# A change to a kernel

A Trainium2 kernel in raw Bass. Each change is traced through the code before it is run; then its result is given, and at the end why.

## The inputs

From the reference program:

~~~python
D_MODEL = 1024
BATCH = 1
SEQ = 256
DEPTH = 1
CHUNK = 64
Q_BLOCK = 128
DA_HEADS = 8
DA_HEAD_DIM = 64
SB_HEADS = 16
SB_HEAD_DIM = 64
DA_QK = DA_HEADS * DA_HEAD_DIM
DA_V = DA_HEADS * 2 * DA_HEAD_DIM
SB_W = SB_HEADS * SB_HEAD_DIM
IN_SIZES = (DA_QK, DA_QK, DA_QK, DA_QK, DA_V, SB_W, SB_W, SB_W, D_MODEL, D_MODEL)
IN_COLS = sum(IN_SIZES)
N_EXPERTS = 32
TOP_K = 4
D_EXPERT = D_MODEL
SWIGLU_LIMIT = 7.0
SWIGLU_ALPHA = 1.702
EXPERT_BLOCK = 256
EPS = 1e-6
kernel_name = "hybrid_diffattn_stickbreak_moe_adaln"
_drawn_inputs = setup_inputs
def setup_inputs(seed: int = 0) -> dict:
    key = jax.random.key(seed)
    ks = jax.random.split(key, 24)
    f32 = jnp.float32
    D, E, F = D_MODEL, N_EXPERTS, D_EXPERT
    nrm = lambda k, shape, s: jax.random.normal(k, shape, f32) * s
    return {
        "x": nrm(ks[0], (BATCH, SEQ, D), 1.0),
        "c": nrm(ks[1], (BATCH, D), 1.0),
        "w_ada": nrm(ks[2], (DEPTH, D, 6 * D), 0.5 * D ** -0.5),
        "b_ada": nrm(ks[3], (DEPTH, 6 * D), 0.02),
        "norm1_g": 1.0 + nrm(ks[4], (DEPTH, D), 0.02),
        "w_in": nrm(ks[5], (DEPTH, D, IN_COLS), D ** -0.5),
        "lam_q1": nrm(ks[6], (DEPTH, DA_HEAD_DIM), 0.1),
        "lam_k1": nrm(ks[7], (DEPTH, DA_HEAD_DIM), 0.1),
        "lam_q2": nrm(ks[8], (DEPTH, DA_HEAD_DIM), 0.1),
        "lam_k2": nrm(ks[9], (DEPTH, DA_HEAD_DIM), 0.1),
        "subln_g": 1.0 + nrm(ks[10], (DEPTH, 2 * DA_HEAD_DIM), 0.02),
        "w_pa": nrm(ks[11], (DEPTH, DA_V, D), DA_V ** -0.5),
        "w_pb": nrm(ks[12], (DEPTH, SB_W, D), SB_W ** -0.5),
        "w_o": nrm(ks[13], (DEPTH, D, D), D ** -0.5),
        "norm2_g": 1.0 + nrm(ks[14], (DEPTH, D), 0.02),
        "router_w": nrm(ks[15], (DEPTH, D, E), D ** -0.5),
        "router_b": nrm(ks[16], (DEPTH, E), 0.01),
        "w_gu": nrm(ks[17], (DEPTH, E, D, 2 * F), D ** -0.5),
        "b_gu": nrm(ks[18], (DEPTH, E, 2 * F), 0.02),
        "w_down": nrm(ks[19], (DEPTH, E, F, D), F ** -0.5),
        "b_down": nrm(ks[20], (DEPTH, E, D), 0.02),
        "final_g": 1.0 + nrm(ks[21], (D,), 0.02),
    }
def setup_inputs(seed=0):
    import zlib
    import numpy as np
    out = dict(_drawn_inputs(seed))
    spreads = {}
    factors = {'norm1_g': 3.512,
     'lam_q1': 4.032,
     'lam_k2': 8.0,
     'subln_g': 10.862,
     'b_gu': 8.0,
     'b_down': 34.804,
     'final_g': 20.578,
     'norm2_g': 3.26,
     'router_b': 4.493}
    for name, (base, spread) in spreads.items():
        noise = np.random.default_rng([zlib.crc32(name.encode()), seed]).standard_normal(out[name].shape)
        drawn = base * np.exp(spread * noise) if base else spread * noise
        out[name] = __import__('jax').numpy.asarray(drawn.astype(out[name].dtype))
    for name, factor in factors.items():
        out[name] = (out[name] * factor).astype(out[name].dtype)
    return out
~~~

## The kernel

This version passes the check below. Parts that the changes do not touch are left out, as marked.

~~~python
import math
from contextlib import ExitStack
import concourse.bass as bass
import numpy as np
from concourse import mybir
F32 = mybir.dt.float32
I32 = mybir.dt.int32
ALU = mybir.AluOpType
ACT = mybir.ActivationFunctionType
AX = mybir.AxisListType
P = 128
D = 1024
T = 256
KT = D // P
TT = T // P
DH = 64
DAH, SBH = 8, 16
CHUNKMASK = 64
NE, TOPK = 32, 4
EPS = 1e-6
LAM_INIT = 0.8 - 0.6 * math.exp(-0.3 * 0)
FAR = 1e30
LIMIT, ALPHA = 7.0, 1.702
CW = 512
ADA = 12
ADA_COLS = 2048
ADA_PARTS = 3
GROUPS = ([("in", g) for g in range(4)]
          + [(w, g) for g in range(4, 12) for w in ("in", "ada")] + [("in", g) for g in range(12, 16)]
          + [(w, half) for w in ("pa", "pb", "o") for half in range(2)])
POS = {group: n for n, group in enumerate(GROUPS)}
FILL = {group: n for n, group in enumerate(group for group in GROUPS if group[0] != "ada")}
VALUES = (4, 5, 10, 11)
CAP = 64
FCAP = 32
FURTHER_BLOCKS = (T - CAP) // FCAP
PAIRS = NE // 2
TOGETHER = NE // 2
R_C, R_N1, R_N2, R_ADA, R_SUB, R_LQ, R_LK, R_END = 0, 8, 16, 24, 72, 73, 74, 75
M_SH1, M_SC1, M_G1, M_SH2, M_SC2, M_G2 = (8 * n for n in range(6))
class Order:
    def __init__(self, engine, sem):
        self.engine, self.sem, self.base, self.steps = engine, sem, 0, 0
    def then(self, instruction):
        instruction.then_inc(self.sem, 1)
        self.steps += 1
        self.engine.wait_ge(self.sem, self.base + self.steps)
    def start_at(self, base):
        self.base, self.steps = base, 0
def build(nc, x, c, w_ada, b_ada, norm1_g, w_in, lam_q1, lam_k1, lam_q2, lam_k2, subln_g, w_pa, w_pb, w_o,
          norm2_g, router_w, router_b, w_gu, b_gu, w_down, b_down, final_g, out):
    ctx = ExitStack()
    with ctx:
        def sb(name, shape, dt=F32):
            return ctx.enter_context(nc.sbuf_tensor(name, shape, dt))
        def sem(name):
            return ctx.enter_context(nc.semaphore(name))
        gu_ring = sb("gu_ring", [P, 16, 2048])
        down_ring = sb("down_ring", [P, 4, 2048])
        qkT = down_ring[:, :, :].rearrange("p s n -> p (s n)").rearrange("p (i b t) -> p i b t", i=2, b=16)
        v_sb = gu_ring[:, 8:10, :].rearrange("p i (t n) -> p i t n", t=TT)
        hT = gu_ring[:, 10, :].rearrange("p (k t) -> p k t", k=KT)
# ... lines 63 to 73 left out
        scratch = sb("scratch", [P, 5120])
        at = [0]
        def part(n):
            at[0] += n
            assert at[0] <= 5120
            return scratch[:, at[0] - n:at[0]]
        da_s = part(4 * 384).rearrange("p (b m n) -> p b m n", b=2, m=2)
        sb_t = part(2 * 384).rearrange("p (b n) -> p b n", b=2)
        rows = (scratch[:, at[0]:at[0] + CW], scratch[:, at[0] - 768:at[0] - 768 + CW], scratch[:, 0:CW])
        ada_sum = scratch[:, at[0]:at[0] + ADA_COLS]
        sb_l = part(3 * 384).rearrange("p (b n) -> p b n", b=3)
        sb_a = part(3 * 384).rearrange("p (b n) -> p b n", b=3)
        dist = part(384)
        c_cols = sb_t[:, 0, 0:256].rearrange("p (k m) -> p k m", k=KT)
        x1T = scratch[:, 0:2048].rearrange("p (k t) -> p k t", k=KT)
        shifted = scratch[:, 0:KT * NE].rearrange("p (k e) -> p k e", k=KT)
        tmp = scratch[:, 2048:3072].rearrange("p (b n) -> p b n", b=2)
        at[0] = 0
# ... lines 92 to 103 left out
        ones = sb("ones", [P, P])
        before = sb("before", [P, P])
# ... lines 106 to 111 left out
        vec = sb("vec", [P, R_END])
        bgu = sb("bgu", [P, NE, 16])
        mod = sb("mod", [P, 48])
        a1 = sb("a1", [P, KT])
# ... lines 116 to 134 left out
        first_of = ident[:, 0:P:32]
# ... lines 136 to 139 left out
        bank = [ctx.enter_context(nc.psum_tensor(f"bank{n}", [P, 512], F32)) for n in range(8)]
        slot_in = [sem(f"slot_in{n}") for n in range(16)]
        down_in = [sem(f"down_in{n}") for n in range(2)]
        ada_in = [sem(f"ada_in{n}") for n in range(KT)]
# ... lines 144 to 147 left out
        router_in = sem("router_in")
        bdown_in = sem("bdown_in")
        fg_in = sem("fg_in")
        out_done = sem("out_done")
        filled = sem("filled")
        ada_first = sem("ada_first")
        rows_ready = sem("rows_ready")
        cols_done = sem("cols_done")
        ada_read = sem("ada_read")
        ada_summed = sem("ada_summed")
        sigmoid_ready = sem("sigmoid_ready")
        gu_used = sem("gu_used")
        down_used = sem("down_used")
# ... lines 161 to 172 left out
        mod_ready = sem("mod_ready")
        emptied = sem("emptied")
# ... lines 175 to 257 left out
        act_own, dve_own = sem("act_own"), sem("dve_own")
        def group_slots(group):
            s = (2 * group + 4) % 8
            return s, s + 1
        def group_chunk(group, h):
            return gu_ring[:, group_slots(group)[h], :].rearrange("p (k n) -> p k n", n=CW)
        def wait_group(eng, group, h):
            chunk = 2 * group + h
            eng.wait_ge(slot_in[group_slots(group)[h]], (chunk // 8 + 1) * 16)
        USES = [7] * 4 + [8] * 4 + [0] * 8
        def ada_chunk(kt):
            return down_ring[:, kt, :] if kt < 4 else gu_ring[:, 7 + kt, :]
        def further_passes(eng, expert, one_pass):
            count = eng.value_load(passes[0:1, 0, bass.ds(expert, 1)], min_val=0, max_val=FURTHER_BLOCKS)
            with eng.If(count > 0):
                before_it = eng.value_load(passes[0:1, 1, bass.ds(expert, 1)], min_val=0, max_val=T * TOPK // FCAP)
                with eng.Fori(0, FURTHER_BLOCKS) as b:
                    with eng.If(count > b):
                        one_pass(b, before_it + b)
        def turn_gate(half):
            return 24 + half + max(0, half - 3)
        def turn_oaT(n):
            return 28 + 2 * n
        def turn_pa(half):
            return 36 + half + (2 if half >= 2 else 0)
        def turn_g1b(n):
            return 38 + n
        TURN_G2B = 42
        EMPTIED_HT = KT
        block = ctx.enter_context(nc.Block())
        @block.sync
        def _(sp):
            for rows_, src in ((slice(R_C, R_N1), c[0, :].rearrange("(r f) -> r f", f=P)),
# ... lines 291 to 293 left out
                               (slice(R_SUB, R_LQ), subln_g[0:1, :])):
                sp.dma_start(xn[rows_, 0, 0:P], src).then_inc(small_in, 16)
            def load_gu(expert, half, j):
                first = 8 * half + 2 * j
                sp.dma_start(gu_ring[:, first:first + 2, :].rearrange("p r n -> p (r n)"),
                             w_gu[0, bass.ds(expert, 1), j * 2 * P:(j + 1) * 2 * P, :]
                             .rearrange("a (p r) n -> p (a r n)", r=2)).then_inc(slot_in[first], 16)
            def load_down(expert, a):
                sp.dma_start(down_ring[:, 2 * a:2 * a + 2, :].rearrange("p s n -> p (s n)"),
                             w_down[0, bass.ds(expert, 1), a * 4 * P:(a + 1) * 4 * P, :]
                             .rearrange("a (p r) n -> p (a r n)", r=4)).then_inc(down_in[a], 16)
            for kt in range(KT):
                sp.dma_start(ada_chunk(kt), w_ada[0, kt * P:(kt + 1) * P, 0:ADA_COLS]).then_inc(ada_in[kt], 16)
            weights = {"in": w_in, "pa": w_pa, "pb": w_pb, "o": w_o}
            for n, (w, g) in enumerate(GROUPS):
                if n == len(GROUPS) - 1:
                    sp.wait_ge(sbpv_done, SBH)
                    for half in range(2):
                        sp.dma_start(y_sb[64 * half:64 * half + NE, :], b_down[0, :, half * 512:(half + 1) * 512]
                                     ).then_inc(bdown_in, 16)
                    for a in range(2):
                        load_down(0, a)
                    load_gu(1, 1, 0)
                if n >= 4:
                    former = GROUPS[n - 4]
                    if former[0] == "ada":
                        sp.wait_ge(ada_read, 2 * (former[1] - 4) + 2)
                    else:
                        sp.wait_ge(filled, 2 * FILL[former] + 2)
                if n == 4:
                    sp.dma_start(bgu_rows, b_gu[0, :, :].rearrange("e (x f) -> (e x) f", f=4 * P)).then_inc(bgu_in, 16)
                    sp.dma_start(rw_sb[:].rearrange("p (j r) e -> p j (r e)", r=2),
                                 router_w[0, :, :].rearrange("(j p r) e -> p j (r e)", p=P, r=2)).then_inc(router_in, 16)
                    sp.dma_start(rb_sb[:], router_b[0:1, :]).then_inc(router_in, 16)
                for h in range(2):
                    slot = group_slots(n)[h]
                    if w == "ada":
                        kt, cols = 2 * (g % 4) + h, slice(g // 4 * ADA_COLS, (g // 4 + 1) * ADA_COLS)
                        sp.dma_start(gu_ring[:, slot, :], w_ada[0, kt * P:(kt + 1) * P, cols]).then_inc(slot_in[slot], 16)
                    else:
                        sp.dma_start(group_chunk(n, h), weights[w][0, h * 512:(h + 1) * 512, g * CW:(g + 1) * CW]
                                     .rearrange("(k p) n -> p k n", p=P)).then_inc(slot_in[slot], 16)
            for j in range(4):
                if j == 2:
                    sp.wait_ge(merged_ready, 4)
                    for pair in (2, 3):
                        load_gu(1, 1, pair)
                if j < 3:
                    sp.wait_ge(filled, 2 * (len(FILL) - 3 + j))
                else:
                    sp.wait_ge(mixed_done, 4)
                load_gu(0, 0, j)
            sp.wait_ge(x1_ready, 4)
            sp.wait_ge(g2b_done, 1)
            load_gu(1, 1, 1)
            def load_item_gu(item, half):
                for j in range(4):
                    sp.wait_ge(gu_used, item * 8 + (2 * j - 14))
                    load_gu(item, half, j)
            def load_item_down(item):
                for a in range(2):
                    sp.wait_ge(down_used, item * 2 + (a - 1))
                    load_down(item, a)
            load_item_gu(2, 0)
# ... lines 358 to 366 left out
            with sp.Fori(TOGETHER // 2 + 1, PAIRS) as n:
                for half in range(2):
                    load_item_gu(n * 2 + half, half)
                    load_item_down(n * 2 + half)
            sp.wait_ge(taken_done, NE + 1)
            sp.dma_start(fgb, final_g.partition_broadcast(P)).then_inc(fg_in, 16)
            for tt in range(TT):
# ... lines 374 to 379 left out
            def tri(m, fill, keep_when, base, step, channel):
                return nc.gpsimd.affine_select(out=m, in_=m, compare_op=keep_when, fill=fill, base=base,
                                               pattern=[[step, P]], channel_multiplier=channel)
# ... lines 383 to 398 left out
            def causal(m):
                v = m.rearrange("p (a n) -> p a n", a=3)[:, 0:3:2, :]
                return nc.gpsimd.affine_select(out=v, in_=v, compare_op=ALU.is_gt, fill=0.0, base=0,
                                               pattern=[[0, 2], [1, P]], channel_multiplier=-1)
# ... lines 403 to 410 left out
        def _(act):
            own = Order(act, act_own)
            A = nc.scalar.activation
# ... lines 414 to 424 left out
            act.wait_ge(ms_ready, 1)
            A(stat[:, 4:6], stat[:, 2:4], ACT.Sqrt).then_inc(root_ready, 1)
            act.wait_ge(lam_done, 1)
            for n in range(2):
                A(lam[:, n:n + 1], bank[(7, 4)[n]][:, 256:257], ACT.Exp).then_inc(lam_exp, 1)
            def copy_rows(part_):
                if part_ == 0:
                    act.wait_ge(ada_first, 1)
                else:
                    act.wait_ge(ada_summed, part_)
                A(rows[part_], bank[5][:, :], ACT.Copy).then_inc(rows_ready, 1)
            copy_rows(0)
            act.wait_ge(xT_done, 4)
            act.wait_ge(mod_ready, 1)
            for kt in range(KT):
                A(hT[:, kt, :], bank[kt // 2][:, (kt % 2) * T:(kt % 2 + 1) * T], ACT.Identity,
                  scale=a1[:, kt:kt + 1], bias=mod[:, M_SH1 + kt:M_SH1 + kt + 1]).then_inc(emptied, 1)
            def empty(g, h, turn):
                act.wait_ge(filled, 2 * FILL["in", g] + h + 1)
                branch, n = g // 6, g % 6
                src, scale = bank[turn % 2][:, :], 1.0
                if g >= 12:
                    b = 4 * (g % 2) + 2 * h
                    dst = gateT[:, (g - 12) // 2, b:b + 2, :].rearrange("p k t -> p (k t)")
                elif g in VALUES:
                    dst = v_sb[:, branch, h, (n - 4) * CW:(n - 3) * CW]
                else:
                    dst = qkT[:, branch, 4 * n + 2 * h:4 * n + 2 * h + 2, :].rearrange("p b t -> p (b t)")
                    scale = DH ** -0.5 if n < 2 else 1.0
                A(dst, src, ACT.Copy, scale=scale).then_inc(emptied, 1)
            def differential(s):
                if s < DAH:
# ... lines 457 to 463 left out
                if s >= 2:
                    h = s - 2
                    act.wait_ge(wT_done, h + 1)
                    if h >= 2:
                        act.wait_ge(pv_done, h - 1)
                    A(da_wT[:, h % 2, :], bank[6][:, 0:384], ACT.Copy).then_inc(wT_ready, 1)
            for g in range(12):
                for h in range(2):
# ... lines 472 to 481 left out
            def weigh(h):
                act.wait_ge(logw_done, h + 1)
                if h >= 3:
                    act.wait_ge(sbpv_done, h - 2)
                A(sb_a[:, h % 3, :], bank[2 + h % 4][:, 0:384], ACT.Exp).then_inc(sbw_ready, 1)
            def log_part(h):
                act.wait_ge(absz_ready, h + 1)
                own.then(A(sb_t[:, h % 2, :], sb_t[:, h % 2, :], ACT.Exp))
                A(sb_t[:, h % 2, :], sb_t[:, h % 2, :], ACT.Ln, bias=1.0).then_inc(ln_ready, 1)
# ... lines 491 to 531 left out
            def copy_back(item):
                act.wait_ge(back_done, item + 2)
                A(back[:], bank[5][:, 0:T], ACT.Copy).then_inc(back_ready, 1)
            def copy_taken(item):
                act.wait_ge(taken_done, item + 1)
                A(x_raw, bank[4][:, :], ACT.Copy).then_inc(xraw_ready, 1)
            def expert(item):
                act.wait_ge(g_done, item + 1)
                A(g_raw, bank[0][:, :], ACT.Copy).then_inc(raw_ready, 1)
                act.wait_ge(gu_used, item * 8 + 8)
                A(u_raw, bank[1][:, :], ACT.Copy).then_inc(raw_ready, 1)
                act.wait_ge(gmin_ready, item + 1)
                A(sig, g_sb, ACT.Sigmoid, scale=ALPHA).then_inc(sig_ready, 1)
                copy_back(item)
                copy_taken(item + 1)
            def further(b, k):
                act.wait_ge(f_taken, k + 1)
                A(x_raw[:, 0:2 * P], bank[4][:, 0:2 * P], ACT.Copy).then_inc(f_xraw, 1)
                act.wait_ge(f_back_done, k + 1)
                A(f_back, bank[5][:, 0:T], ACT.Copy).then_inc(f_back_ready, 1)
                act.wait_ge(f_gu_done, k + 1)
                A(g_raw, bank[0][:, :], ACT.Copy).then_inc(f_raw, 1)
                act.wait_ge(f_gmin, k + 1)
                A(sig[:, :, :, 0:FCAP], g_sb[:, :, :, 0:FCAP], ACT.Sigmoid, scale=ALPHA).then_inc(f_sig, 1)
# ... lines 556 to 570 left out
        def _(dve):
            own = Order(dve, dve_own)
            V = nc.vector
            def root_mean(n, tiles_done):
                dve.wait_ge(sq_done, 2 * tiles_done)
                V.tensor_scalar(stat[:, 2:4], stat[:, 0:2], 1.0 / D, EPS, ALU.mult, ALU.add).then_inc(ms_ready, 1)
                dve.wait_ge(root_ready, n)
                own.then(V.reciprocal(stat[:, 6:8], stat[:, 4:6]))
            dve.wait_ge(vecT_done, 1)
            V.tensor_copy(vec[:], bank[7][:, 0:R_END]).then_inc(vec_ready, 1)
            dve.wait_ge(vec_ready, 1)
            V.tensor_tensor(lam[:, 3:4], vec[:, R_LQ:R_LQ + 1], vec[:, R_LK:R_LK + 1], ALU.mult).then_inc(vec_ready, 1)
            V.tensor_scalar(nsub[:], vec[:, R_SUB:R_SUB + 1], 1.0 - LAM_INIT, None, ALU.mult).then_inc(vec_ready, 1)
            dve.wait_ge(pairsT_done, 1)
            by_pairs = bank[5][:, 0:24].rearrange("p (r n) -> p r n", r=2)
            V.tensor_copy(vec[:, R_N2:R_N2 + KT].rearrange("p (j r) -> p r j", r=2), by_pairs[:, :, 0:4])
            own.then(V.tensor_copy(vec[:, R_ADA + M_SH2:R_ADA + M_G2].rearrange("p (j r) -> p r j", r=2),
                                   by_pairs[:, :, 4:12]))
            V.tensor_copy(c_cols, vec[:, R_C:R_C + KT].unsqueeze(2).to_broadcast([P, KT, 32])).then_inc(vec_ready, 1)
            root_mean(1, 1)
            dve.wait_ge(vecT_done, 1)
# ... lines 592 to 596 left out
            own.then(V.tensor_tensor(lam[:, 2:3], lam[:, 1:2], lam[:, 0:1], ALU.subtract))
            own.then(V.tensor_scalar(lam[:, 2:3], lam[:, 2:3], -LAM_INIT, None, ALU.add))
            dve.wait_ge(consts, 4)
            own.then(V.scalar_tensor_tensor(dist[:], dist[:], -1.0, dist[:], op0=ALU.mult, op1=ALU.max))
            V.memset(dist[0:64, 64:128], FAR)
            own.then(V.memset(dist[0:64, 128 + 192:384], FAR))
            dve.wait_ge(cols_done, 1)
            own.then(V.tensor_tensor(mod[:, 0:16], bank[7][:, 0:16], vec[:, R_ADA:R_ADA + 16], ALU.add))
            V.scalar_tensor_tensor(a1[:], mod[:, M_SC1:M_SC1 + 8], 1.0, vec[:, R_N1:R_N1 + 8],
                                   op0=ALU.add, op1=ALU.mult).then_inc(mod_ready, 1)
            dve.wait_ge(bgu_done, 1)
            V.tensor_copy(bgu[:].rearrange("p e (x j) -> p j e x", j=4),
                          bank[6][:, :].rearrange("p (j e x) -> p j e x", j=4, x=4)).then_inc(vec_ready, 1)
            def ada_products(g):
                if g == 8:
                    dve.wait_ge(ada_summed, 1)
                for h in range(2):
                    kt, group = 2 * (g % 4) + h, POS["ada", g]
                    wait_group(dve, group, h)
                    chunk, c_col = gu_ring[:, group_slots(group)[h], :], vec[:, R_C + kt:R_C + kt + 1]
                    if kt == 0:
                        last = V.tensor_scalar(ada_sum, chunk, c_col, None, ALU.mult)
                    else:
                        dve.wait_ge(ada_read, 2 * (g - 4) + h)
                        last = V.scalar_tensor_tensor(ada_sum, chunk, c_col, ada_sum, op0=ALU.mult, op1=ALU.add)
                    last.then_inc(ada_read, 1)
            ada_products(4)
            ada_products(5)
            SPAN = [slice(0, 128), slice(128, 384)]
            for s in range(DAH + 3):
                if s < DAH:
                    b = s % 2
                    for m in range(2):
# ... lines 630 to 636 left out
                        for t in range(TT):
                            V.tensor_reduce(smax[:, b, 2 * m + t:2 * m + t + 1], da_s[:, b, m, SPAN[t]], AX.X,
                                            ALU.max, negate=True).then_inc(max_ready, 1)
                if 1 <= s <= DAH:
                    h, b = s - 1, (s - 1) % 2
# ... lines 642 to 673 left out
            def minus_abs(h):
                z, l = bank[2 + h % 4][:, 0:384], sb_l[:, h % 3, :]
                dve.wait_ge(z_done, h + 1)
                if h >= 3:
                    dve.wait_ge(logw_done, h - 2)
                own.then(V.tensor_scalar(l, z, 0.0, None, ALU.max))
                V.scalar_tensor_tensor(sb_t[:, h % 2, :], l, -2.0, z, op0=ALU.mult, op1=ALU.add
                                       ).then_inc(absz_ready, 1)
            def softplus(h):
                dve.wait_ge(ln_ready, h + 1)
                V.tensor_tensor(sb_l[:, h % 3, :], sb_l[:, h % 3, :], sb_t[:, h % 2, :], ALU.add
                                ).then_inc(splus_ready, 1)
            dve.wait_ge(ada_summed, 2)
            dve.wait_ge(root_ready, 2)
            own.then(V.reciprocal(osq[:], osq[:]))
            V.tensor_tensor(oav, oav, osq[:].unsqueeze(2).to_broadcast([P, 16, P]), ALU.mult).then_inc(oa_ready, 1)
            for pair in range(SBH // 2 + 2):
                if pair < SBH // 2:
                    if pair:
                        dve.wait_ge(splus_ready, 2 * pair)
                    for h in (2 * pair, 2 * pair + 1):
                        minus_abs(h)
                    for h in (2 * pair, 2 * pair + 1):
                        softplus(h)
                if pair == 0:
                    dve.wait_ge(cols_done, ADA_PARTS)
                    own.then(V.tensor_tensor(mod[:, 16:48], bank[7][:, 16:48], vec[:, R_ADA + 16:R_ADA + 48], ALU.add))
                    V.scalar_tensor_tensor(a2[:], mod[:, M_SC2:M_SC2 + 8], 1.0, vec[:, R_N2:R_N2 + 8],
                                           op0=ALU.add, op1=ALU.mult).then_inc(mod_ready, 1)
                if pair == SBH // 2:
                    dve.wait_ge(filled, 2 * FILL["in", 15] + 2)
                    for kt in range(KT):
                        V.tensor_scalar(g1diag[:, kt, :], ident[:], mod[:, M_G1 + kt:M_G1 + kt + 1], None, ALU.mult
# ... lines 707 to 714 left out
            dve.wait_ge(router_in, 32)
            def over_experts(columns):
                return columns.unsqueeze(2).to_broadcast([P, KT, NE])
            own.then(V.tensor_tensor(shifted, rw_sb[:], over_experts(mod[:, M_SH2:M_SH2 + KT]), ALU.mult))
# ... lines 719 to 722 left out
            for half in range(2):
                dve.wait_ge(emptied, EMPTIED_HT + turn_pa(2 * half + 1) + 1)
                own.then(V.tensor_tensor(mergedT[:, 4 * half:4 * half + 4, :], mergedT[:, 4 * half:4 * half + 4, :],
                                         gateT[:, 0, 4 * half:4 * half + 4, :], ALU.mult))
            for n in range(4):
                blk = slice(2 * n, 2 * n + 2)
                dst = mergedT[:, blk, :].rearrange("p k t -> p (k t)")
                dve.wait_ge(filled, 2 * FILL["pb", 0] + n + 1)
                own.then(V.tensor_tensor(tmp[:, n % 2, :], bank[2 + n][:, :],
                                         gateT[:, 1, blk, :].rearrange("p k t -> p (k t)"), ALU.mult))
                V.tensor_tensor(dst, dst, tmp[:, n % 2, :], ALU.add).then_inc(merged_ready, 1)
            dve.wait_ge(merged_ready, 4)
            dve.wait_ge(shift_done, 1)
# ... lines 736 to 754 left out
            def add_mixed(n):
                tt, cols = n // 2, slice((n % 2) * 512, (n % 2 + 1) * 512)
                dve.wait_ge(mixed_done, n + 1)
                if n >= 2:
                    dve.wait_ge(x1_ready, n - 1)
                own.then(V.tensor_tensor(tmp[:, n % 2, :], bank[(0, 1, 6, 7)[n]][:, :], g1b[:, cols], ALU.mult))
                V.tensor_tensor(xres[:, tt, cols], xres[:, tt, cols], tmp[:, n % 2, :], ALU.add).then_inc(x1_ready, 1)
            def rank(tt):
                dve.wait_ge(rank_done, tt + 1)
                own.then(V.scalar_tensor_tensor(r1[:, tt, 0:NE], bank[2 + tt][:, 0:NE], 1.0, sel[:, tt, :],
                                                op0=ALU.add, op1=ALU.mult))
            def pick_first(tt):
                return V.tensor_scalar(onehot[:, tt, :], iota[:], r1[:, tt, 0:1], None, ALU.is_equal)
# ... lines 768 to 802 left out
            def pick(item):
                for tt in range(TT):
                    last = V.tensor_scalar(onehot[:, tt, :], iota[:], r1[:, tt, bass.ds(item, 1)], None, ALU.is_equal)
                    if tt == 0:
                        own.then(last)
                last.then_inc(onehot_ready, 1)
            def take(item):
                dve.wait_ge(takenT_done, item + 1)
                own.then(V.tensor_tensor(xT, blocks(6), wide(a2[:, :]), ALU.mult))
                V.tensor_tensor(xT, xT, wide(mod[:, M_SH2:M_SH2 + 8]), ALU.add).then_inc(xTe_ready, 1)
            def blocks(b):
                return bank[b][:, :].rearrange("p (j a s) -> p j a s", j=4, a=2)
            def wide(t):
                return t.rearrange("p (a j) -> p j a", a=2).unsqueeze(3).to_broadcast([P, 4, 2, CAP])
# ... lines 817 to 823 left out
            def add_given(item):
                for n in range(4):
                    tt, half = n // 2, n % 2
                    cols = slice(half * 512, (half + 1) * 512)
                    dve.wait_ge(given_done, item * 4 + (n + 5))
                    V.tensor_tensor(xres[:, tt, cols], xres[:, tt, cols], bank[4 + n][:, :], ALU.add
                                    ).then_inc(given_added, 1)
# ... lines 831 to 856 left out
            FURTHER = 1 + 1 + 1 + 1 + 1
# ... lines 858 to 862 left out
                def by_rows(t):
                    return t.rearrange("p (a j) -> p j a", a=2).unsqueeze(3).to_broadcast([P, 4, 2, FCAP])
                def by_quarters(t):
                    return t.rearrange("p (q c) -> p c q", c=2).unsqueeze(3).to_broadcast([P, 2, 4, FCAP])
# ... lines 867 to 900 left out
            PER = 3 + 1 + 1 + 2 + 1 + 1
# ... lines 902 to 921 left out
        def _(pe):
            M = nc.tensor.matmul
# ... lines 924 to 937 left out
                for tt in range(TT):
                    last = nc.tensor.transpose(bank[kt // 2][:, (kt % 2) * T + tt * P:(kt % 2) * T + (tt + 1) * P],
                                               xn[:, tt, kt * P:(kt + 1) * P], ident[:])
                if kt % 2:
                    last.then_inc(xT_done, 1)
            def ada_products(kt, chunk):
                for q in range(4):
                    last = M(bank[5][32 * q:32 * q + 32, :], c_cols[:, kt, :], chunk[:, q * CW:(q + 1) * CW],
                             start=kt == 0, stop=kt == KT - 1, skip_group_check=True)
                return last
            def ada_rows(part_):
                pe.wait_ge(rows_ready, part_)
                pe.wait_ge(ada_read, 8 * part_)
                for q in range(4):
                    last = M(bank[5][32 * q:32 * q + 32, :], ones[:, 0:32], ada_sum[:, q * CW:(q + 1) * CW],
                             start=True, stop=True, skip_group_check=True)
                last.then_inc(ada_summed, 1)
            def ada_columns(part_):
                pe.wait_ge(rows_ready, part_ + 1)
                for q in (0, 2):
                    in_pairs = 4 * part_ + q in (M_SH2 // 4, M_SC2 // 4)
                    for blk in range(4):
                        cols = slice(16 * part_ + 4 * q + blk, 16 * part_ + 4 * q + blk + 5, 4)
                        first = 2 * P * (blk // 2) + blk % 2
                        block_rows = rows[part_][:, first:first + 2 * P - 1:2] if in_pairs else rows[part_][:, blk * P:(blk + 1) * P]
                        last = M(bank[7][:, cols], block_rows, first_of[:, q:q + 2], start=True, stop=True)
                last.then_inc(cols_done, 1)
            pe.wait_ge(vec_ready, 4)
            pe.wait_ge(lam_exp, 2)
            for kt in range(KT):
                pe.wait_ge(ada_in[kt], 16)
                last = ada_products(kt, ada_chunk(kt))
            last.then_inc(ada_first, 1)
            ada_columns(0)
            def take_turn(turn):
                pe.wait_ge(emptied, EMPTIED_HT + max(0, turn - 1))
                return bank[turn % 2]
            def project(g, h, b, turn):
                group = POS["in", g]
                dst = bank[turn % 2]
                if b == 0:
                    if turn:
                        take_turn(turn)
                    for n in range(2):
                        wait_group(pe, group, n)
                if g in VALUES:
                    for kt in range(KT) if b == 0 else ():
                        last = M(dst[:, :], hT[:, kt, h * P:(h + 1) * P], group_chunk(group, kt // 4)[:, kt % 4, :],
                                 start=kt == 0, stop=kt == KT - 1)
                        if kt == KT - 1:
                            last.then_inc(filled, 1)
                    return
                cols = slice((2 * h + b) * P, (2 * h + b + 1) * P)
                for kt in range(KT):
                    if turn == 0 and b == 0:
                        pe.wait_ge(emptied, max(2, kt + 1))
                    last = M(dst[:, b * T:(b + 1) * T], group_chunk(group, kt // 4)[:, kt % 4, cols],
                             hT[:, kt, :], start=kt == 0, stop=kt == KT - 1)
                if b:
                    last.then_inc(filled, 1)
            def differential(s):
                if s < DAH:
# ... lines 1000 to 1002 left out
                    for m in range(2):
# ... lines 1004 to 1006 left out
                        M(dst[:, 0:128], q[:, 0:P], k[:, 0:P], start=True, stop=True)
                        M(dst[:, 128:384], q[:, P:T], k, start=True, stop=True).then_inc(scores_done, 1)
                if 2 <= s < DAH + 2:
                    h = s - 2
# ... lines 1011 to 1016 left out
                if s >= 3:
# ... lines 1018 to 1020 left out
                        pe.wait_ge(pv_read, h)
                    dst, wt = bank[4], da_wT[:, h % 2, :]
                    cols = slice(h * P, (h + 1) * P)
                    M(dst[:, 0:128], wt[:, 0:P], v_sb[:, 0, 0, cols], start=True, stop=True)
                    M(dst[:, 128:256], wt[:, P:2 * P], v_sb[:, 0, 0, cols], start=True, stop=False)
                    M(dst[:, 128:256], wt[:, 2 * P:3 * P], v_sb[:, 0, 1, cols], start=False, stop=True).then_inc(pv_done, 1)
            for g in range(12):
                for h in range(2):
                    for b in range(2):
                        project(g, h, b, 2 * g + h)
                    s = 2 * (g - 6) + h
                    if 0 <= s < DAH + 3:
                        differential(s)
# ... lines 1034 to 1042 left out
            def heads_z(pair):
                if pair == 0:
                    pe.wait_ge(scores_ready, 2 * DAH)
                if pair == 1:
                    pe.wait_ge(pv_read, DAH)
                    pe.wait_ge(rows_ready, ADA_PARTS)
                if pair >= 2:
                    pe.wait_ge(sbw_ready, 2 * pair - 2)
# ... lines 1051 to 1060 left out
            def heads_log(pair):
                for h in (2 * pair, 2 * pair + 1):
                    z, l = bank[2 + h % 4], sb_l[:, h % 3, :]
                    pe.wait_ge(splus_masked, h + 1)
                    M(z[:, 0:384], neg_tri, l, start=False, stop=False, skip_group_check=True)
                    M(z[:, 128:256], neg_ones, l[:, 256:384], start=False, stop=True, skip_group_check=True
                      ).then_inc(logw_done, 1)
            def heads_values(pair):
                pe.wait_ge(sbw_masked, 2 * pair + 2)
                if pair == 0:
                    pe.wait_ge(wT_ready, DAH)
                if pair == 1:
                    pe.wait_ge(mod_ready, 2)
                if pair >= 2:
                    pe.wait_ge(obT_ready, pair - 1)
                for n in range(2):
                    for i in range(2):
                        h = 2 * pair + i
                        dst = bank[6 + pair % 2][64 * i:64 * i + 64, :]
# ... lines 1080 to 1083 left out
                        else:
                            M(dst[:, 128:256], v_sb[:, 1, 1, cols], a[:, 256:384], start=False, stop=True,
                              skip_group_check=True).then_inc(sbpv_done, 1)
            def stick_breaking(s):
                pair = s // 2
                if s % 2 == 0:
                    if pair >= 1:
                        heads_log(pair - 1)
                    if pair < SBH // 2:
                        heads_z(pair)
                elif pair >= 1:
                    heads_values(pair - 1)
            def branch_block(group, h, b, src, dst):
                for kt in range(KT):
                    last = M(dst[:, b * T:(b + 1) * T], group_chunk(group, kt // 4)[:, kt % 4, (2 * h + b) * P:(2 * h + b + 1) * P],
                             src[:, kt, :], start=kt == 0, stop=kt == KT - 1)
                if b:
                    last.then_inc(filled, 1)
            for s in range(24):
                half, b = s // 2, s % 2
# ... lines 1104 to 1149 left out
            def mix(tt, half, kts):
                dst = bank[(0, 1, 6, 7)[2 * tt + half]]
                for kt in kts:
                    last = M(dst[:, :], mergedT[:, kt, tt * P:(tt + 1) * P],
                             group_chunk(POS["o", half], kt // 4)[:, kt % 4, :], start=kt == 0, stop=kt == KT - 1,
                             skip_group_check=True)
                return last
            def transpose_x1(tt, half, b):
                pe.wait_ge(x1_ready, 2 * tt + half + 1)
                for n in range(4):
                    first = half * 512 + (n // 2) * 2 * P + n % 2
                    last = nc.tensor.transpose(bank[b + half][:, n * P:(n + 1) * P],
                                               xres[:, tt, first:first + 2 * P - 1:2], ident[:])
                last.then_inc(xT_done, 1)
            def logits(tt, half):
                pe.wait_ge((x1T_low, x1T_high)[half], tt + 1)
                for kt in range(4 * half, 4 * half + 4):
                    last = M(bank[4 + tt][:, 0:NE], x1T[:, kt, tt * P:(tt + 1) * P], rw_sb[:, kt, :], start=kt == 0,
                             stop=kt == KT - 1, skip_group_check=True)
                if half:
                    last.then_inc(logits_done, 1)
            def rank(tt):
                pe.wait_ge(sel_ready, tt + 1)
                if tt:
                    M(bank[3][:, 0:NE], ones[:], sel[:, 0, :], start=True, stop=False)
                M(bank[2 + tt][:, 0:NE], before[:], sel[:, tt, :], start=not tt, stop=True).then_inc(rank_done, 1)
            def keep_busy(count, b):
                for _ in range(count):
                    M(bank[b][:, 0:P], ident[:], ones[:], start=True, stop=True, skip_group_check=True)
# ... lines 1179 to 1201 left out
            def take(item, tiles=range(TT), early=False):
                if early:
                    pe.wait_ge(first_picked, 1)
                else:
                    pe.wait_ge(onehot_ready, item + 1)
                for tt in tiles:
                    for a in range(2):
                        last = M(bank[4][64 * a:64 * a + 64, :], onehot[:, tt, :], xn[:, tt, a * 512:(a + 1) * 512],
                                 start=tt == 0, stop=tt == TT - 1, skip_group_check=True)
                if tiles[-1] == TT - 1:
                    last.then_inc(taken_done, 1)
            def transposes_by_pairs(b, src):
                for j in range(4):
                    first = (j // 2) * 2 * P + j % 2
                    last = nc.tensor.transpose(bank[b][:, j * P:(j + 1) * P], src[:, first:first + 2 * P - 1:2], ident[:])
                return last
            def transposes_by_fours(b, src):
                for j in range(4):
                    last = nc.tensor.transpose(bank[b][:, j * P:(j + 1) * P], src[:, j:4 * P:4], ident[:])
                return last
            def take_transposed(item):
                pe.wait_ge(xraw_ready, item + 1)
                transposes_by_pairs(6, x_raw).then_inc(takenT_done, 1)
            def way_back(item):
                pe.wait_ge(gated_ready, item + 2)
                for tt in range(TT):
                    last = nc.tensor.transpose(bank[5][:, tt * P:(tt + 1) * P],
                                               gated[:, tt, :, :].rearrange("p a s -> p (a s)"), ident[:])
                last.then_inc(back_done, 1)
            def give(item):
                pe.wait_ge(y_ready, item + 2)
                pe.wait_ge(back_ready, item + 2)
                for n in range(4):
                    tt, a = n // 2, n % 2
                    rows_ = slice(64 * a, 64 * a + 64)
                    M(bank[4 + n][:, :], back[rows_, tt * P:(tt + 1) * P], y_sb[rows_, :], start=True, stop=True
                      ).then_inc(given_done, 1)
            def expert(item, half, fills):
                pe.wait_ge(xTe_ready, item + 1)
                def gate_up(kt, parts):
                    for f in parts:
                        a = f % 2
                        last = M(bank[f // 2][64 * a:64 * a + 64, :], xT[:, kt % 4, kt // 4, :],
                                 gu_ring[:, 8 * half + kt, f * 512:(f + 1) * 512],
                                 start=kt == 0, stop=kt == KT - 1, skip_group_check=True)
                    if f == 3:
                        last.then_inc(gu_used, 1)
                    elif kt == KT - 1:
                        last.then_inc(g_done, 1)
# ... lines 1251 to 1349 left out
_INS = ["x", "c", "w_ada", "b_ada", "norm1_g", "w_in", "lam_q1", "lam_k1", "lam_q2", "lam_k2", "subln_g", "w_pa", "w_pb",
        "w_o", "norm2_g", "router_w", "router_b", "w_gu", "b_gu", "w_down", "b_down", "final_g"]
def kernel(**inputs):
    import concourse.bacc as bacc
    from concourse.bass_utils import run_bass_kernel_spmd
    nc = bacc.Bacc("TRN2", target_bir_lowering=False, num_devices=1)
    arrays, args = {}, []
    for name in _INS:
        a = np.ascontiguousarray(inputs[name])
        arrays[f"in_{name}"] = a
        args.append(nc.dram_tensor(f"in_{name}", a.shape, mybir.dt.from_np(a.dtype), kind="ExternalInput").ap())
    args.append(nc.dram_tensor("out", (1, T, D), F32, kind="ExternalOutput").ap())
    build(nc, *args)
    return run_bass_kernel_spmd(nc, [arrays], core_ids=[0]).results[0]["out"]
~~~

## The check

Each version is built for the chip and then run in the instruction-level simulator with its race detector on. The run must end, and the outputs must be finite and agree with the reference within bounds. A version can fail by a data race, a semaphore race, a deadlock, NaN or inf, wrong values, a read of memory that it has not written, or a refusal by the build. The simulator fills memory that was never written with NaN and refuses most reads of bytes that still belong to an earlier tile.

## Change 1, to the kernel above

~~~diff
--- before.py
+++ after.py
@@ -81,6 +81,7 @@
         sb_t = part(2 * 384).rearrange("p (b n) -> p b n", b=2)
         rows = (scratch[:, at[0]:at[0] + CW], scratch[:, at[0] - 768:at[0] - 768 + CW], scratch[:, 0:CW])
         ada_sum = scratch[:, at[0]:at[0] + ADA_COLS]
+        second_sum = scratch[:, at[0] + 2 * CW:at[0] + 4 * CW]
         sb_l = part(3 * 384).rearrange("p (b n) -> p b n", b=3)
         sb_a = part(3 * 384).rearrange("p (b n) -> p b n", b=3)
         dist = part(384)
@@ -151,6 +152,8 @@
         out_done = sem("out_done")
         filled = sem("filled")
         ada_first = sem("ada_first")
+        ada_second = sem("ada_second")
+        ada_late = [sem(f"ada_late{n}") for n in range(KT)]
         rows_ready = sem("rows_ready")
         cols_done = sem("cols_done")
         ada_read = sem("ada_read")
@@ -265,8 +268,9 @@
             chunk = 2 * group + h
             eng.wait_ge(slot_in[group_slots(group)[h]], (chunk // 8 + 1) * 16)
         USES = [7] * 4 + [8] * 4 + [0] * 8
-        def ada_chunk(kt):
-            return down_ring[:, kt, :] if kt < 4 else gu_ring[:, 7 + kt, :]
+        def ada_chunk(kt, a):
+            chunk = down_ring[:, kt, :] if kt < 4 else gu_ring[:, 7 + kt, :]
+            return chunk.rearrange("p (q n) -> p q n", q=2)[:, :, a * CW:(a + 1) * CW]
         def further_passes(eng, expert, one_pass):
             count = eng.value_load(passes[0:1, 0, bass.ds(expert, 1)], min_val=0, max_val=FURTHER_BLOCKS)
             with eng.If(count > 0):
@@ -302,10 +306,21 @@
                 sp.dma_start(down_ring[:, 2 * a:2 * a + 2, :].rearrange("p s n -> p (s n)"),
                              w_down[0, bass.ds(expert, 1), a * 4 * P:(a + 1) * 4 * P, :]
                              .rearrange("a (p r) n -> p (a r n)", r=4)).then_inc(down_in[a], 16)
-            for kt in range(KT):
-                sp.dma_start(ada_chunk(kt), w_ada[0, kt * P:(kt + 1) * P, 0:ADA_COLS]).then_inc(ada_in[kt], 16)
+            def load_group_chunk(n, h):
+                w, g = GROUPS[n]
+                slot = group_slots(n)[h]
+                sp.dma_start(group_chunk(n, h), weights[w][0, h * 512:(h + 1) * 512, g * CW:(g + 1) * CW]
+                             .rearrange("(k p) n -> p k n", p=P)).then_inc(slot_in[slot], 16)
             weights = {"in": w_in, "pa": w_pa, "pb": w_pb, "o": w_o}
+            for a in range(2):
+                for kt in range(KT):
+                    sp.dma_start(ada_chunk(kt, a), w_ada[0, kt * P:(kt + 1) * P, 0:ADA_COLS]
+                                 .rearrange("p (q n) -> p q n", q=2)[:, :, a * CW:(a + 1) * CW]).then_inc((ada_in, ada_late)[a][kt], 16)
+                for n in range(2):
+                    load_group_chunk(n, a)
             for n, (w, g) in enumerate(GROUPS):
+                if n < 2:
+                    continue
                 if n == len(GROUPS) - 1:
                     sp.wait_ge(sbpv_done, SBH)
                     for half in range(2):
@@ -331,8 +346,7 @@
                         kt, cols = 2 * (g % 4) + h, slice(g // 4 * ADA_COLS, (g // 4 + 1) * ADA_COLS)
                         sp.dma_start(gu_ring[:, slot, :], w_ada[0, kt * P:(kt + 1) * P, cols]).then_inc(slot_in[slot], 16)
                     else:
-                        sp.dma_start(group_chunk(n, h), weights[w][0, h * 512:(h + 1) * 512, g * CW:(g + 1) * CW]
-                                     .rearrange("(k p) n -> p k n", p=P)).then_inc(slot_in[slot], 16)
+                        load_group_chunk(n, h)
             for j in range(4):
                 if j == 2:
                     sp.wait_ge(merged_ready, 4)
@@ -428,21 +442,20 @@
             for n in range(2):
                 A(lam[:, n:n + 1], bank[(7, 4)[n]][:, 256:257], ACT.Exp).then_inc(lam_exp, 1)
             def copy_rows(part_):
-                if part_ == 0:
-                    act.wait_ge(ada_first, 1)
-                else:
-                    act.wait_ge(ada_summed, part_)
+                act.wait_ge(ada_summed, part_)
                 A(rows[part_], bank[5][:, :], ACT.Copy).then_inc(rows_ready, 1)
-            copy_rows(0)
+            act.wait_ge(ada_first, 1)
+            A(rows[0][0:64, :], bank[5][0:64, :], ACT.Copy).then_inc(rows_ready, 1)
             act.wait_ge(xT_done, 4)
-            act.wait_ge(mod_ready, 1)
             for kt in range(KT):
+                if kt % 4 == 0:
+                    act.wait_ge(mod_ready, kt // 4 + 1)
                 A(hT[:, kt, :], bank[kt // 2][:, (kt % 2) * T:(kt % 2 + 1) * T], ACT.Identity,
                   scale=a1[:, kt:kt + 1], bias=mod[:, M_SH1 + kt:M_SH1 + kt + 1]).then_inc(emptied, 1)
             def empty(g, h, turn):
                 act.wait_ge(filled, 2 * FILL["in", g] + h + 1)
                 branch, n = g // 6, g % 6
-                src, scale = bank[turn % 2][:, :], 1.0
+                src, scale = bank[(4, 6)[h] if g == 1 else turn % 2][:, :], 1.0
                 if g >= 12:
                     b = 4 * (g % 2) + 2 * h
                     dst = gateT[:, (g - 12) // 2, b:b + 2, :].rearrange("p k t -> p (k t)")
@@ -600,10 +613,25 @@
             own.then(V.scalar_tensor_tensor(dist[:], dist[:], -1.0, dist[:], op0=ALU.mult, op1=ALU.max))
             V.memset(dist[0:64, 64:128], FAR)
             own.then(V.memset(dist[0:64, 128 + 192:384], FAR))
-            dve.wait_ge(cols_done, 1)
-            own.then(V.tensor_tensor(mod[:, 0:16], bank[7][:, 0:16], vec[:, R_ADA:R_ADA + 16], ALU.add))
-            V.scalar_tensor_tensor(a1[:], mod[:, M_SC1:M_SC1 + 8], 1.0, vec[:, R_N1:R_N1 + 8],
-                                   op0=ALU.add, op1=ALU.mult).then_inc(mod_ready, 1)
+            def first_norm(a):
+                def of(columns):
+                    return columns.rearrange("p (q n) -> p q n", q=2)[:, :, 4 * a:4 * a + 4]
+                dve.wait_ge(cols_done, a + 1)
+                own.then(V.tensor_tensor(of(mod[:, 0:16]), of(bank[7][:, 0:16]), of(vec[:, R_ADA:R_ADA + 16]), ALU.add))
+                V.scalar_tensor_tensor(a1[:, 4 * a:4 * a + 4], mod[:, M_SC1 + 4 * a:M_SC1 + 4 * a + 4], 1.0,
+                                       vec[:, R_N1 + 4 * a:R_N1 + 4 * a + 4], op0=ALU.add, op1=ALU.mult).then_inc(mod_ready, 1)
+            first_norm(0)
+            summed = second_sum.rearrange("p (q n) -> p q n", q=2)
+            for kt in range(KT):
+                dve.wait_ge(ada_late[kt], 16)
+                c_col = vec[:, R_C + kt:R_C + kt + 1]
+                if kt == 0:
+                    last = V.tensor_scalar(summed, ada_chunk(kt, 1), c_col, None, ALU.mult)
+                else:
+                    dve.wait_ge(ada_second, kt)
+                    last = V.scalar_tensor_tensor(summed, ada_chunk(kt, 1), c_col, summed, op0=ALU.mult, op1=ALU.add)
+                last.then_inc(ada_second, 1)
+            first_norm(1)
             dve.wait_ge(bgu_done, 1)
             V.tensor_copy(bgu[:].rearrange("p e (x j) -> p j e x", j=4),
                           bank[6][:, :].rearrange("p (j e x) -> p j e x", j=4, x=4)).then_inc(vec_ready, 1)
@@ -696,7 +724,7 @@
                     for h in (2 * pair, 2 * pair + 1):
                         softplus(h)
                 if pair == 0:
-                    dve.wait_ge(cols_done, ADA_PARTS)
+                    dve.wait_ge(cols_done, ADA_PARTS + 1)
                     own.then(V.tensor_tensor(mod[:, 16:48], bank[7][:, 16:48], vec[:, R_ADA + 16:R_ADA + 48], ALU.add))
                     V.scalar_tensor_tensor(a2[:], mod[:, M_SC2:M_SC2 + 8], 1.0, vec[:, R_N2:R_N2 + 8],
                                            op0=ALU.add, op1=ALU.mult).then_inc(mod_ready, 1)
@@ -941,8 +969,8 @@
                 if kt % 2:
                     last.then_inc(xT_done, 1)
             def ada_products(kt, chunk):
-                for q in range(4):
-                    last = M(bank[5][32 * q:32 * q + 32, :], c_cols[:, kt, :], chunk[:, q * CW:(q + 1) * CW],
+                for q in range(2):
+                    last = M(bank[5][32 * q:32 * q + 32, :], c_cols[:, kt, :], chunk[:, q, :],
                              start=kt == 0, stop=kt == KT - 1, skip_group_check=True)
                 return last
             def ada_rows(part_):
@@ -966,9 +994,13 @@
             pe.wait_ge(lam_exp, 2)
             for kt in range(KT):
                 pe.wait_ge(ada_in[kt], 16)
-                last = ada_products(kt, ada_chunk(kt))
+                last = ada_products(kt, ada_chunk(kt, 0))
             last.then_inc(ada_first, 1)
-            ada_columns(0)
+            pe.wait_ge(rows_ready, 1)
+            for blk in range(4):
+                last = M(bank[7][:, blk:blk + 9:8], rows[0][0:64, blk * P:(blk + 1) * P], first_of[0:64, 0:2],
+                         start=True, stop=True)
+            last.then_inc(cols_done, 1)
             def take_turn(turn):
                 pe.wait_ge(emptied, EMPTIED_HT + max(0, turn - 1))
                 return bank[turn % 2]
@@ -976,8 +1008,7 @@
                 group = POS["in", g]
                 dst = bank[turn % 2]
                 if b == 0:
-                    if turn:
-                        take_turn(turn)
+                    take_turn(turn)
                     for n in range(2):
                         wait_group(pe, group, n)
                 if g in VALUES:
@@ -989,8 +1020,6 @@
                     return
                 cols = slice((2 * h + b) * P, (2 * h + b + 1) * P)
                 for kt in range(KT):
-                    if turn == 0 and b == 0:
-                        pe.wait_ge(emptied, max(2, kt + 1))
                     last = M(dst[:, b * T:(b + 1) * T], group_chunk(group, kt // 4)[:, kt % 4, cols],
                              hT[:, kt, :], start=kt == 0, stop=kt == KT - 1)
                 if b:
@@ -1024,7 +1053,30 @@
                     M(dst[:, 0:128], wt[:, 0:P], v_sb[:, 0, 0, cols], start=True, stop=True)
                     M(dst[:, 128:256], wt[:, P:2 * P], v_sb[:, 0, 0, cols], start=True, stop=False)
                     M(dst[:, 128:256], wt[:, 2 * P:3 * P], v_sb[:, 0, 1, cols], start=False, stop=True).then_inc(pv_done, 1)
-            for g in range(12):
+            def project_rows(g, a):
+                wait_group(pe, POS["in", g], a)
+                for h in range(2):
+                    dst = bank[((0, 1), (4, 6))[g][h]]
+                    for b in range(2):
+                        for kt in range(4 * a, 4 * a + 4):
+                            if g == 0 and h == 0 and b == 0:
+                                pe.wait_ge(emptied, max(2, kt + 1))
+                            last = M(dst[:, b * T:(b + 1) * T],
+                                     group_chunk(POS["in", g], a)[:, kt % 4, (2 * h + b) * P:(2 * h + b + 1) * P],
+                                     hT[:, kt, :], start=kt == 0 and b == 0, stop=kt == KT - 1 and b == 1,
+                                     skip_group_check=True)
+                    if a == 1:
+                        last.then_inc(filled, 1)
+            for g in range(2):
+                project_rows(g, 0)
+            pe.wait_ge(ada_second, KT)
+            for blk in range(8):
+                last = M(bank[7][:, 4 + blk + 4 * (blk // 4):5 + blk + 4 * (blk // 4)], second_sum[:, blk * P:(blk + 1) * P],
+                         ones[:, 0:1], start=True, stop=True)
+            last.then_inc(cols_done, 1)
+            for g in range(2):
+                project_rows(g, 1)
+            for g in range(2, 12):
                 for h in range(2):
                     for b in range(2):
                         project(g, h, b, 2 * g + h)
@@ -1070,7 +1122,7 @@
                 if pair == 0:
                     pe.wait_ge(wT_ready, DAH)
                 if pair == 1:
-                    pe.wait_ge(mod_ready, 2)
+                    pe.wait_ge(mod_ready, 3)
                 if pair >= 2:
                     pe.wait_ge(obT_ready, pair - 1)
                 for n in range(2):
~~~

### Trace

**Step 1. The hunks in order.**
- scratch: `second_sum`, 1024 columns inside `ada_sum`.
- semaphores: `ada_second`, eight `ada_late`.
- `ada_chunk(kt, a)`: a [P, 2, 512] view.
- sync: the first w_ada part is loaded in halves, with groups 0 and 1 interleaved; the loop skips n < 2.
- ACT: a 64-row copy of bank 5, `mod_ready` awaited twice, group 1 emptied from banks 4 and 6.
- DVE: `first_norm(a)` and a second-half sum.
- `cols_done` target becomes ADA_PARTS + 1.
- PE: two-quadrant `ada_products`, new column matmuls, `project_rows` for g = 0, 1, main loop from 2, `mod_ready` 3.

**Step 2. Where does `second_sum` lie?**
da_s takes 0..1536 and sb_t 1536..2304, so at[0] = 2304. `second_sum` is 3328..4352, `rows[0]` is 2304..2816, and dist starts at 4608. The copy into `rows[0]` and the DVE sum are disjoint. c_cols (1536..1792) is disjoint too. The next printed writer is `ada_products(4)` through `ada_sum`. It follows `first_norm(1)`, which waits `cols_done` 2, posted by the last matmul reading `second_sum`. Matmuls complete in order, so all eight reads are over.

**Step 3. Do the halves carry the right columns?**
The view "p (q n)" with q=2 has n=1024. For a=0 it takes columns 0:512 and 1024:1536; for a=1, 512:1024 and 1536:2048. Source and destination views agree. PE q=0 writes bank 5 rows 0:32 (shift blocks 0-3), q=1 rows 32:64 (scale blocks 0-3). These are separate quadrants, so their `start` flags do not disturb each other.
The copy fills `rows[0][0:64, :]`, and PE reads just those rows with `first_of[0:64, 0:2]`, selecting rows 0 and 32. `blk:blk+9:8` gives columns blk and blk+8: 0/8, 1/9, 2/10, 3/11. The unwritten rows 64:128 are never read.

**Step 4. The second half's values.**
DVE kt=0 waits `ada_late[0]` and multiplies; kt=3 waits `ada_late[3]` and `ada_second` 3; kt=7 waits `ada_second` 7. The in-place sum therefore never starts before its predecessor completes. The operands are SBUF, starting at partition 0, with a [P, 1] scalar.
PE waits `ada_second` 8. Columns `4+blk+4*(blk//4)` are 4..7 for blk 0..3 and 12..15 for blk 4..7. Multiplying by `ones[:, 0:1]` sums over partitions, which completes the contraction. The fill of `ones` is unprinted; DVE's `consts` 4 wait precedes `ada_second`, and which fills those four count is left out.

**Step 5. `first_norm` and bank 7.**
a=0 reads bank 7 columns 0:4 and 8:12; a=1 reads 4:8 and 12:16. `own.then` orders mod before a1. Can PE write bank 7 while DVE reads it for a=0? PE's second columns follow `ada_second` 8, which DVE posts after that read completed under `own.then`. ACT uses kt 0..3 after `mod_ready` 1 and kt 4..7 after 2, matching the four columns each call writes. The second call writes columns other than those ACT is reading.

**Step 6. Semaphore totals.**
`rows_ready`: 1 from the short copy, then `copy_rows(1)` and `(2)` give 2 and 3; `ada_columns(part_)` waits part_+1, so it still fits. `cols_done`: two new posts plus parts 1 and 2 make 4, the new DVE target. `mod_ready`: 1, 2, then 3 after a2; PE pair 1 waits 3. Any waiter on these in unprinted lines cannot be judged.

**Step 7. Is there a cycle?**
sync issues all 16 half loads and four group chunks without waiting; n=2 and 3 also have no wait. PE's first rows need `slot_in[4]` and `slot_in[6]` at 16, plus `emptied` 4, which depends on `mod_ready` 1 and `cols_done` 1, posted earlier by PE. Then PE waits for `ada_second` 8, which needs DMAs and `first_norm(0)` only. The a=1 rows wait `emptied` 5..8, from `mod_ready` 2, from `cols_done` 2, already posted by PE. The chain is acyclic.

**Step 8. The split accumulation.**
For g=0, h=0: b=0 kt=0 has `start`; kt 1..3 add. b=1 kt=0 has no `start`. Does it add old transpose data in columns 256:512? The Trainium skill's PSUM page says `first_mm` clears the whole bank's bits over the quadrants written, so b=1 kt=0 finds clear bits and overwrites, and later ones add. M=128 covers all four quadrants. After the pause, kt 4..7 add onto set bits. The matmuls in between write bank 7, so banks 0, 1, 4, 6 keep their bits.
`stop` appears only at b=1 kt=7; the same page says `last_mm` has no observable effect, and `skip_group_check=True` is set.

**Step 9. Banks 0 and 1 against ACT reads.**
hT blocks 0,1 come from bank 0, and 2,3 from bank 1. The first write to bank 0 waits `emptied` 2. Bank 1 is first written after kt=3's wait of 4. By then ACT has left both. For kt 4..7 ACT reads banks 2 and 3, which project_rows does not touch.

**Step 10. Banks 4 and 6.**
Bank 4 held the lam column, read before `lam_exp` 2, which PE awaited. Filled counts come as 1, 2 for g=0 and 3, 4 for g=1, matching `empty`, which reads bank 4 then 6. Turn 4 waits `emptied` 11 and turn 5 waits 12; bank 0's prior use needs 9 and bank 1's 10.
Bank 6 is also the source of `bgu`. Its PE producer is in unprinted lines. The bgu_rows load needs `filled` 2; a producer after `take_turn(5)` would be ordered behind the bank 6 copy, while one earlier in g=2, or one inside a g=1 iteration now skipped, would fail. No printed line decides this.

**Step 11. Reuse of the staging buffers.**
qkT aliases `down_ring`, which DVE now reads later. The first `empty` waits `filled` 1, posted after PE's `ada_second` 8 wait, so all DVE reads are complete. `gu_ring` 11..14 are refilled much later by printed code; other aliases are left out. The removed `ada_first` branch of `copy_rows` is replaced by an explicit wait. The removed turn 0 `emptied` wait moved into `project_rows`.

**Step 12. Weighing.**
No printed line yields a fault. The riskiest new access is the late DVE read of `ada_chunk(kt, 1)` against qkT writes, closed by `pe.wait_ge(ada_second, KT)` before any `filled`. The remaining exposure is the unseen bank 6 producer and any unseen `mod_ready` or `cols_done` waiter. The forecast is a pass.

Verdict before the run: it passes the check (chance of passing: 77 in 100).

### Result

The version passed the check. It also gave the right result on a Trainium2 chip.

## Why change 1 passed

A near version failed with a semaphore race:

~~~text
SemaphoreRace: PE (I-1881) waits for semaphore $118 ada_in0 >= 16, which can be met by SP (I-57) (incremented it to 16) and also by SP (I-67) (incremented it to 32): on hardware the wait may pass after either.
~~~

From that version to this one:

~~~diff
--- before.py
+++ after.py
@@ -154,4 +154,5 @@
         ada_first = sem("ada_first")
         ada_second = sem("ada_second")
+        ada_late = [sem(f"ada_late{n}") for n in range(KT)]
         rows_ready = sem("rows_ready")
         cols_done = sem("cols_done")
@@ -315,5 +316,5 @@
                 for kt in range(KT):
                     sp.dma_start(ada_chunk(kt, a), w_ada[0, kt * P:(kt + 1) * P, 0:ADA_COLS]
-                                 .rearrange("p (q n) -> p q n", q=2)[:, :, a * CW:(a + 1) * CW]).then_inc(ada_in[kt], 16)
+                                 .rearrange("p (q n) -> p q n", q=2)[:, :, a * CW:(a + 1) * CW]).then_inc((ada_in, ada_late)[a][kt], 16)
                 for n in range(2):
                     load_group_chunk(n, a)
@@ -623,5 +624,5 @@
             summed = second_sum.rearrange("p (q n) -> p q n", q=2)
             for kt in range(KT):
-                dve.wait_ge(ada_in[kt], 32)
+                dve.wait_ge(ada_late[kt], 16)
                 c_col = vec[:, R_C + kt:R_C + kt + 1]
                 if kt == 0:
~~~

The easiest place to break was the split of each `w_ada` chunk into two loads. `sp` issues the `a = 0` load of a chunk and, ten transfers later, the `a = 1` load of the same chunk, with no wait between them.

In the near version both ended in `.then_inc(ada_in[kt], 16)`, while `pe.wait_ge(ada_in[kt], 16)` was meant to see only the first. The message says so for kt = 0: I-57 takes `ada_in0` to 16, I-67 takes it to 32, and the wait of I-1881 can be met by either. The ten ids match eight `ada_chunk` loads and two group loads.

The rule comes from the message. The Trainium skill's DMA page gives the chip's side: engines finish independently, so early increments of a later DMA can fill the count before the earlier one has landed, and each in-flight buffer needs its own semaphore. PE could then multiply `chunk[:, q, :]` before its bytes arrive; wrong values from this were not run on a chip.

Here `(ada_in, ada_late)[a][kt]` gives each load its own semaphore, so 16 on either has one source. PE waits on `ada_in`, DVE on `ada_late[kt]`. The passing kernel before the change had one load per `ada_in[kt]`.

The trace in hindsight. The forecast was right, but no step asks whether one semaphore could have served both loads; step 4 merely quotes the `ada_late` waits and step 7 counts the sixteen loads. Steps 2, 8, 9 and 11 close the other main risks.

Step 7 is false in "needs DMAs and `first_norm(0)` only": in queue order DVE also passes earlier waits such as `dve.wait_ge(consts, 4)` and `root_ready` before it posts `ada_second`. The conclusion of no cycle stands.

Step 10's bank 6 producer, step 6's other waiters, step 11's other aliases and step 4's fill of `ones` rest on left-out lines. The pass settles them for the checker, and the chip run gave the right result.

To carry over. When one load is split into two that are both in flight and a wait counts only the first, check that each has its own completion semaphore, since a wait for 16 on a shared one can be met by increments of the later load.
